# A change to a kernel

A Trainium2 kernel in Tile for eight cores. Each change is traced through the code before it is run; then its result is given, and at the end why.

## The inputs

From the reference program:

~~~python
D_MODEL = 1024
BATCH = 1
SEQ = 512
DEPTH = 1
N_META = 16
RET_HEADS = 4
RET_QK_DIM = D_MODEL // RET_HEADS
RET_WIDTH = 2 * D_MODEL
RET_V_DIM = RET_WIDTH // RET_HEADS
RET_CHUNK = 64
GLA_HEADS = 4
GLA_K_DIM = (D_MODEL // 2) // GLA_HEADS
GLA_WIDTH = D_MODEL
GLA_V_DIM = GLA_WIDTH // GLA_HEADS
GLA_GATE_RANK = 16
GLA_GATE_TAU = 16.0
GLA_CHUNK = 16
ROPE_BASE = 10000.0
EPS = 1e-6
IN_SIZES = (RET_HEADS * RET_QK_DIM, RET_HEADS * RET_QK_DIM, RET_WIDTH, RET_WIDTH,
            GLA_HEADS * GLA_K_DIM, GLA_HEADS * GLA_K_DIM, GLA_WIDTH, GLA_WIDTH,
            GLA_GATE_RANK, D_MODEL, D_MODEL)
IN_COLS = sum(IN_SIZES)
kernel_name = "hybrid_retention_gla_gated_merge"
_drawn_inputs = setup_float32
def setup_float32(seed: int = 0) -> dict:
    key = jax.random.key(0)
    ks = jax.random.split(key, 12)
    f = jnp.float32
    gk_dim = GLA_HEADS * GLA_K_DIM
    return {
        "x": jax.random.normal(ks[0], (BATCH, SEQ, D_MODEL), f),
        "meta_tokens": jax.random.normal(ks[1], (N_META, D_MODEL), f),
        "norm_gain": 1.0 + 0.02 * jax.random.normal(ks[2], (DEPTH, D_MODEL), f),
        "w_in": jax.random.normal(ks[3], (DEPTH, D_MODEL, IN_COLS), f) * D_MODEL ** -0.5,
        "w_gate_up": jax.random.normal(ks[4], (DEPTH, GLA_GATE_RANK, gk_dim), f) * GLA_GATE_RANK ** -0.5,
        "b_gate": 0.01 * jax.random.normal(ks[5], (DEPTH, gk_dim), f),
        "ret_norm_gain": 1.0 + 0.02 * jax.random.normal(ks[6], (DEPTH, RET_WIDTH), f),
        "gla_norm_gain": 1.0 + 0.02 * jax.random.normal(ks[7], (DEPTH, GLA_WIDTH), f),
        "w_branch_ret": jax.random.normal(ks[8], (DEPTH, RET_WIDTH, D_MODEL), f) * RET_WIDTH ** -0.5,
        "w_branch_gla": jax.random.normal(ks[9], (DEPTH, GLA_WIDTH, D_MODEL), f) * GLA_WIDTH ** -0.5,
        "w_out": jax.random.normal(ks[10], (DEPTH, D_MODEL, D_MODEL), f) * D_MODEL ** -0.5,
        "final_norm_gain": 1.0 + 0.02 * jax.random.normal(ks[11], (D_MODEL,), f),
    }
def setup_float32(seed=0):
    import zlib
    import numpy as np
    out = dict(_drawn_inputs(seed))
    spreads = {}
    factors = {'norm_gain': 3.193,
     'b_gate': 29.745,
     'ret_norm_gain': 31.427,
     'gla_norm_gain': 32.69,
     'final_norm_gain': 7.984}
    for name, (base, spread) in spreads.items():
        noise = np.random.default_rng([zlib.crc32(name.encode()), seed]).standard_normal(out[name].shape)
        drawn = base * np.exp(spread * noise) if base else spread * noise
        out[name] = __import__('jax').numpy.asarray(drawn.astype(out[name].dtype))
    for name, factor in factors.items():
        out[name] = (out[name] * factor).astype(out[name].dtype)
    return out
def setup_inputs():
    return {k: jnp.asarray(v).astype(jnp.bfloat16) for k, v in setup_float32(0).items()}
~~~

## The kernel

This version passes the check below. Parts that the changes do not touch are left out, as marked.

~~~python
import numpy as np
from concourse import bass, mybir
from concourse.libnrt import PhysicalAddress, TRN2_NUM_CORES_PER_NODE, get_dma_mask_from_physical, logical_to_physical_core_id
from concourse.kernels.custom_comms.operand import DstId, remote_transfer
BF = mybir.dt.bfloat16
F32 = mybir.dt.float32
ACT = mybir.ActivationFunctionType
ALU = mybir.AluOpType
EPS = 1e-6
GROUPS = [list(range(8))]
XR = 128
RW = 512 - XR
SW = 1024
GW = 256 + XR
def input_shard_spec():
    return {}
def rope_tables():
    half = 128
# ... lines 19 to 22 left out
    dec = np.zeros((4, 128, 10), np.float32)
# ... lines 24 to 33 left out
def body(tc, ins, outs):
# ... lines 35 to 39 left out
    cs_d = nc.inline_tensor(cs_np.astype(ml_dtypes.bfloat16), name="rope_cs")
# ... lines 41 to 45 left out
    with tc.sbuf_pool(name="const", bufs=1) as const, tc.sbuf_pool(name="main", bufs=1) as main, \
            tc.sbuf_pool(name="w2", bufs=1) as w2p, tc.sbuf_pool(name="pre", bufs=1) as pre, \
            tc.sbuf_pool(name="s2", bufs=1) as S2, tc.psum_pool(name="p2a", bufs=1) as P2A:
        xt = main.tile([128, 5, 1024], BF, name="xt")
        gain8 = const.tile([8, 128], BF, name="gain8")
        quadm = const.tile([128, 128], F32, name="quadm")
        w1 = main.tile([128, 8, 512], BF, name="w1")
        def w_src(col, n, k0=0, k1=8):
            return w_in[0, 128 * k0:128 * k1, bass.ds(col, n)].rearrange("(k p) c -> p k c", p=128)
        warm = const.tile([128, 512], BF, name="warm")
        neghalf = const.tile([128, 5], F32, name="neghalf")
        ident = const.tile([128, 128], BF, name="ident")
# ... lines 58 to 64 stand in the diff
        nc.vector.memset(warm[:], 0.0)
        nc.vector.memset(neghalf[:], -0.5)
        nc.vector.memset(ones[:], 1.0)
        nc.vector.memset(ss[:], 1.0)
        nc.vector.memset(xt[0:32, 4, :], 0.0)
        nc.gpsimd.memset(ident[:], 1.0)
        nc.gpsimd.affine_select(ident[:], ident[:], pattern=[[1, 128]], compare_op=ALU.is_equal, fill=0.0, base=0, channel_multiplier=-1)
        warmup(17, 256)
        nc.sync.dma_start(out=xt[:, 0, :], in_=x[0, 0:128, :])
        nc.scalar.dma_start(out=xt[:, 1, :], in_=x[0, 128:256, :])
        nc.scalar.dma_start(out=gain8[:], in_=ins["norm_gain"][0, :].rearrange("(k p) -> k p", p=128))
        nc.scalar.activation(fr_w[:], neghalf[:, 0:1], ACT.Square)
        pid = nc.partition_id()
        col1 = nc.s_assert_within(pid * 512 + (pid // 4) * 5136 + 2048, 2048, 2048 + 7 * 512 + 5136)
        nc.sync.dma_start(out=w1[:, 0:4, :], in_=w_src(col1, 512, 0, 4))
        nc.sync.dma_start(out=w1[:, 4:8, :], in_=w_src(col1, 512, 4, 8))
        trim = const.tile([128, 128], BF, name="trim")
        gainT = const.tile([128, 8], F32, name="gainT")
# ... lines 83 to 86 left out
        hg = pid % 4
# ... lines 88 to 92 left out
        dec = const.tile([128, 10], F32, name="dec")
        hg = nc.s_assert_within(hg, 0, 3)
# ... lines 95 to 103 left out
        def U(k, c0=0, c1=512):
            return uTa[:, k, c0:c1] if k < KS else uTb[:, k - KS, c0:c1]
        def UM(k, n=32):
            return uMa[:, k, 0:n] if k < KS else uMb[:, k - KS, 0:n]
        stage = main.tile([128, 4, SW], BF, name="stage")
        recv = main.tile([64, 8, SW], BF, name="recv")
        allf = [main.tile([128, 8, 256], BF, name=f"allf{i}") for i in range(2)]
        w2 = main.tile([128, 8, max(RW, GW)], BF, name="w2")
        v5 = main.tile([128, 5, 512], BF, name="v5")
        S5 = main.tile([128, 5, 512], BF, name="S5")
        G4 = xt[:, 0:4, 0:512]
        hgain = main.tile([128, 512], BF, name="hgain")
        wr = w2p.tile([128, 16, 1024], BF, name="wr")
        wg2 = w2p.tile([128, 8, 1024], BF, name="wg2")
        wo = w2p.tile([128, 8, 1024], BF, name="wo")
        xres = [main.tile([128, 256], BF, name=f"xres{i}") for i in range(2)]
        fgain = main.tile([128, 256], BF, name="fgain")
        R = main.tile([128, 5], F32, name="R")
        R2 = main.tile([128, 5], F32, name="R2")
        Rh = main.tile([128, 5], F32, name="Rh")
        Rs = main.tile([128, 4], F32, name="Rs")
        Rd = main.tile([128, 4], F32, name="Rd")
        nRd = main.tile([128, 1], F32, name="nRd")
        Rd2 = main.tile([128, 4], F32, name="Rd2")
# ... lines 128 to 130 left out
                pta = P.tile([128, KS, 128], BF, name="ps")
                ptb = P.tile([128, 8 - KS, 128], BF, name="ps")
            else:
                pt = P2A.tile([128, 8, 32], BF, name="pt0")
# ... lines 135 to 141 left out
        def sumsq(t):
            n = 128 if t < 4 else 32
            if t in (0, 2):
                sq = pre.tile([128, 1024], BF, name="sqd")
                nc.vector.tensor_tensor_reduce(sq[:n], xt[:n, t, :], xt[:n, t, :], 1.0 / 1024, 0.0, ALU.mult, ALU.add, ss[:n, t:t + 1])
            else:
                sq = pre.tile([128, 1024], BF, name="sqa")
                nc.scalar.activation(sq[:n], xt[:n, t, :], ACT.Square, scale=1.0 / 32, accum_out=ss[:n, t:t + 1])
        def rstd_a(a, b):
            nc.vector.tensor_scalar(R[:, a:b], ss[:, a:b], EPS, None, ALU.add)
            nc.gpsimd.tensor_tensor(R[:, a:b], R[:, a:b], neghalf[:, a:b], ALU.pow)
        def rstd_b(a, b):
            nc.vector.tensor_tensor(R2[:, a:b], R[:, a:b], R[:, a:b], ALU.mult)
        def load_k(dst, name, q):
            nc.sync.dma_start(out=dst[:, 4 * q:4 * q + 4, :], in_=ins[name][0, 512 * q:512 * q + 512, :].rearrange("(k p) c -> p k c", p=128))
        def load_phase2():
            nc.sync.dma_start(out=fgain[:], in_=ins["final_norm_gain"][:].rearrange("(g f) -> g f", g=4).unsqueeze(1).to_broadcast([4, 32, 256]))
            for X in range(2):
                for cg in range(4):
                    src = x[0, 256 * X:256 * X + 256, 256 * cg:256 * cg + 256].rearrange("(l c) f -> c l f", c=8)[bass.ds(pid, 1)]
                    nc.sync.dma_start(out=xres[X][32 * cg:32 * cg + 32, :], in_=src.rearrange("o l f -> (o l) f"))
            load_k(wg2, "w_branch_gla", 0)
            load_k(wg2, "w_branch_gla", 1)
            for q in range(3):
                load_k(wr, "w_branch_ret", q)
        def load_wo(q):
            nc.sync.dma_start(out=wo[:, 2 * q:2 * q + 2, :], in_=ins["w_out"][0, 256 * q:256 * q + 256, :].rearrange("(k p) c -> p k c", p=128))
        def proj512(P, ts, w, mid=None):
            pss = [P.tile([128, 512], F32, name="ps") for t in ts]
            for hf in range(2):
                for i, (ps, t) in enumerate(zip(pss, ts)):
                    for k in range(4 * hf, 4 * hf + 4):
                        nc.tensor.matmul(ps[:], U(k, 128 * t, 128 * t + 128), w[:, k, :], start=k == 0, stop=k == 7, skip_group_check=True)
                if hf == 0 and mid is not None:
                    mid()
            return pss
        def proj_first(P, w, early):
            pss = [P.tile([128, 512], F32, name="ps") for t in range(2)]
# ... lines 180 to 199 left out
        def ret_g(P, B, t):
            ps = P.tile([128, 512], F32, name="ps")
            for k in range(8):
                nc.tensor.matmul(ps[:, 0:RW], U(k, 128 * t, 128 * t + 128), w2[:, k, 0:RW], start=k == 0, stop=k == 7)
            sg = B.tile([128, RW], BF, name="sg")
            nc.scalar.activation(sg[:], ps[:, 0:RW], ACT.Silu, scale=R[:, t:t + 1])
            (nc.vector if t < 3 else nc.gpsimd).tensor_tensor(G4[:, t, 0:RW], sg[:], hgain[:, 0:RW], ALU.mult)
        def av_mm(P, t):
            ps = P.tile([128, 512], F32, name="ps")
# ... lines 209 to 221 left out
        def ret_av(P, B, t):
            ps = av_mm(P, t)
            mv, rs = av_stat(B, t, ps)
            av_out(B, t, ps, mv, rs)
        def av_out(B, t, ps, mv, rs):
            on = B.tile([128, 512], BF, name="on")
# ... lines 228 to 249 left out
            ps = P.tile([128, 512], F32, name="ps")
# ... lines 251 to 263 left out
        def gla_av(P, B, t):
# ... lines 265 to 271 left out
            ps = P.tile([128, 512], F32, name="ps")
# ... lines 273 to 276 left out
            nc.scalar.activation(junk[:], ps[:, 0:256], ACT.Square, scale=Rs[:, t:t + 1], accum_out=so[:])
            og = B.tile([128, 256], BF, name="og")
            nc.vector.tensor_scalar(so[:], so[:], EPS, None, ALU.add)
            nc.gpsimd.tensor_tensor(so[:], so[:], neghalf[:, 0:1], ALU.pow)
            nc.vector.tensor_tensor(og[:], ps[:, 0:256], G4[:, t, 0:256], ALU.mult)
            nc.vector.tensor_scalar(stage[:, t, 0:256], og[:], so[:], R[:, t:t + 1], ALU.mult, ALU.mult)
        def meta_v(ps, w, n):
            for kk in range(2):
                for j in range(4):
                    nc.tensor.matmul(ps[32 * j:32 * j + 32, 0:n], UM(2 * j + kk), w[:, 2 * j + kk, 0:n],
                                     start=kk == 0, stop=kk == 1, skip_group_check=True)
        with tc.collective(replica_groups=GROUPS, shared_outs=[recv[:], allf[0][:], allf[1][:]], sems=4) as cc:
            def a2a(t, c0, c1):
                cc.remote_dma_broadcast_einops(recv[16 * t:16 * t + 16, :, c0:c1], stage[:, t, c0:c1],
                                               remote_sem=cc.sems[t // 2], rearrange="R (r S) f -> S r R f")
            def a2a_early(t):
                a2a(t, 512, 1024)
            def a2a_late(t):
# ... lines 295 to 412 stand in the diff
                        wgk = A.tile([128, 8, 128], BF, name="wgk")
                        nc.sync.dma_start(out=wgk[:], in_=w_src(6656 + g * 128, 128))
                        wgq = A.tile([128, 8, 128], BF, name="wgq")
                        nc.sync.dma_start(out=wgq[:], in_=w_src(6144 + g * 128, 128))
                        wgv = A.tile([128, 8, 256], BF, name="wgv")
                        nc.sync.dma_start(out=wgv[:], in_=w_src(7168 + g * 256, 256))
                        nc.sync.dma_start(out=w2[:, :, 0:256], in_=w_src(8192 + g * 256, 256))
# ... lines 420 to 430 stand in the diff
                        tms = []
                        for t in range(2):
                            tm = B.tile([128, 512], BF, name="tm")
                            nc.scalar.activation(tm[:], pv[t][:], ACT.Tanh, scale=Rh[:, t:t + 1])
                            tms.append(tm)
                        nc.vector.tensor_scalar(nbg[:], bg16[:], -1.0, None, ALU.mult)
                        nc.vector.tensor_scalar(Rh[:, 2:4], R[:, 2:4], 0.5, None, ALU.mult)
                        nc.vector.tensor_scalar(Rs[:], R[:, 0:4], 1.0 / 16, None, ALU.mult)
                        dumm = A.tile([128, 1], F32, name="dumm")
                        nc.scalar.activation(dumm[:], neghalf[:, 0:1], ACT.Softplus)
                        pl = P.tile([128, 5, 16], F32, name="ps")
                        for t in range(5):
                            for k in range(8):
                                lhs = U(k, 128 * t, 128 * t + 128) if t < 4 else UM(k)
                                n = 128 if t < 4 else 32
                                nc.tensor.matmul(pl[0:n, t, :], lhs, wlr[:, k, :], start=k == 0, stop=k == 7, skip_group_check=True)
                        gln = A.tile([128, 5, 16], BF, name="gln")
                        nc.vector.tensor_tensor(gln[:, 0:4, :], pl[:, 0:4, :], R[:, 0:4].unsqueeze(2).to_broadcast([128, 4, 16]), ALU.mult)
# ... lines 449 to 451 left out
                        pk = P.tile([128, 512], F32, name="ps")
                        for k in range(8):
                            nc.tensor.matmul(pk[:], wgk[:, k, :], U(k), start=k == 0, stop=k == 7)
                        pgl = P.tile([16, 544], BF, name="ps")
# ... lines 456 to 460 left out
                        pm = P2A.tile([128, 32], F32, name="pt0")
# ... lines 462 to 464 left out
                        pq = P.tile([128, 512], F32, name="ps")
# ... lines 466 to 477 left out
                        psz = P.tile([128, 512], F32, name="ps")
                        nc.tensor.matmul(psz[:], wup[:], glrT[:, 16:528], start=True, stop=True)
                        pm = P2A.tile([128, 32], F32, name="pt0")
# ... lines 481 to 542 left out
                            ps = P.tile([128, 512], F32, name="ps")
# ... lines 544 to 569 left out
                        pg = [gla_gp(P, 0), gla_gp(P, 1)]
# ... lines 571 to 580 left out
                        ps = P.tile([128, 512], F32, name="ps")
                        nc.tensor.matmul(ps[:], kmr[:].rearrange("p a b -> p (a b)"), qm[:], start=True, stop=True)
                        nc.scalar.copy(Sm, ps[:])
                        ps = P.tile([128, 512], F32, name="ps")
# ... lines 585 to 587 left out
                        ps = P.tile([128, 512], F32, name="ps")
                        for m in range(2):
                            nc.tensor.matmul(ps[:, 256 * m:256 * m + 256], kl[512][:, 128 * m:128 * m + 128], ql[512][:, 256:512], start=True, stop=True, skip_group_check=True)
                        gla_ge(B, 0, pg[0])
                        gla_ge(B, 1, pg[1])
                        nc.vector.tensor_copy(S5[:, 2, :], ps[:])
                        gla_av(P, B, 0)
                        gla_av(P, B, 1)
                        gla_me(B, 2, pm2[0])
                        a2a_late(0)
                        a2a_late(1)
                        nc.gpsimd.memset(wr[0:1, 12, 0:1], 0.0)
                        load_k(wr, "w_branch_ret", 3)
                        a2a_early(2)
                        gla_m(P, B, (3,))
                        a2a_early(3)
                        gla_ge(B, 2, gla_gp(P, 2))
                        gla_av(P, B, 2)
                        a2a_late(2)
# ... lines 607 to 757 stand in the diff
~~~

## The check

Each version is built for the chip and then run in the instruction-level simulator with its race detector on. The run must end, and the outputs must be finite and agree with the reference within bounds. A version can fail by a data race, a semaphore race, a deadlock, NaN or inf, wrong values, a read of memory that it has not written, or a refusal by the build. The simulator fills memory that was never written with NaN and refuses most reads of bytes that still belong to an earlier tile. Tile gives a tile its slot at its first write; tiles of one tag take their slots in the order in which the code first writes them, while other ready work may be reordered; a deadlock over slots is found when the kernel is built.

## Change 1, to the kernel above

~~~diff
--- before.py
+++ after.py
@@ -58,7 +58,7 @@
         ones = const.tile([128, 1], F32, name="ones")
         ss = main.tile([128, 5], F32, name="ss")
         pa = P2A.tile([128, 512], F32, name="pa")
-        def warmup(n, w=512):
+        def warmup(n, w=512, pa=pa):
             for _ in range(n):
                 nc.tensor.matmul(pa[:, 0:w], warm[:, 0:128], warm[:, 0:w], start=True, stop=True)
         fr_w = const.tile([128, 1], F32, name="fr_w")
@@ -295,118 +295,165 @@
                 a2a(t, 0, 512)
             def a2a_wait(X):
                 cc.wait_inc(cc.sems[X], 64, acquire=[recv[32 * X:32 * X + 32]])
-            with tc.sbuf_pool(name="ph1", bufs=2) as B, tc.psum_pool(name="p1", bufs=6) as P:
-                def prologue():
-                    pgn = P.tile([128, 8], BF, name="ps")
-                    nc.tensor.transpose(pgn[:], gain8[:], ident[0:8, 0:8])
-                    nc.vector.tensor_copy(gainT[:], pgn[:])
-                    xpose(P, 0)
-                    warmup(2)
-                    xpose(P, 1)
-                    warmup(2)
-                    sumsq(0)
-                    sumsq(1)
-                    nc.gpsimd.memset(trim[:], 1.0)
-                    nc.gpsimd.affine_select(trim[:], trim[:], pattern=[[1, 128]], compare_op=ALU.is_ge, fill=0.0, base=0, channel_multiplier=-1)
-                with tc.If(pid < 4) as cmp:
-                    h = nc.s_assert_within(pid, 0, 3)
-                    with tc.sbuf_pool(name="ra", bufs=1) as A:
-                        wk = A.tile([128, 8, 256], BF, name="wk")
-                        nc.sync.dma_start(out=wk[:], in_=w_src(1024 + h * 256, 256))
-                        wq = A.tile([128, 8, 256], BF, name="wq")
-                        nc.sync.dma_start(out=wq[:], in_=w_src(h * 256, 256))
-                        tk = A.tile([128, 2, 528], BF, name="tk")
-                        nc.sync.dma_start(out=tk[:], in_=cs_d[:, :, :])
-                        nc.sync.dma_start(out=w2[:, :, 0:256], in_=w_src(4096 + h * 512, 256))
-                        nc.sync.dma_start(out=w2[:, :, 256:RW], in_=w_src(4096 + h * 512 + 256, RW - 256))
-                        nc.sync.dma_start(out=hgain[:], in_=ins["ret_norm_gain"][0:1, bass.ds(h * 512, 512)].to_broadcast([128, 512]))
-                        load_phase2()
-                        prologue()
-                        kTm = A.tile([128, 2, 4, 32], BF, name="kTm")
-                        nc.gpsimd.memset(kTm[:], 0.0)
-                        vs = A.tile([128, 5], F32, name="vs")
-                        pv = proj_first(P, w1, False)
-                        rstd_b(0, 2)
-                        nc.vector.tensor_tensor(vs[:, 0:2], R2[:, 0:2], dec[:, 5:7], ALU.mult)
-                        nc.vector.tensor_scalar(v5[:, 0, :], pv[0][:], vs[:, 0:1], None, ALU.mult)
-                        nc.scalar.mul(v5[:, 1, :], pv[1][:], vs[:, 1:2])
-                        rstd_a(2, 5)
-                        rstd_b(2, 5)
-                        nc.vector.tensor_tensor(vs[:, 2:4], R2[:, 2:4], dec[:, 7:9], ALU.mult)
-                        pv = proj512(P, (2, 3), w1)
-                        nc.vector.tensor_scalar(v5[:, 2, :], pv[0][:], vs[:, 2:3], None, ALU.mult)
-                        nc.scalar.mul(v5[:, 3, :], pv[1][:], vs[:, 3:4])
-                        psm = P.tile([128, 512], F32, name="ps")
-                        meta_v(psm, w1, 512)
-                        nc.vector.tensor_tensor(Rd[:], R[:, 0:4], dec[:, 0:4], ALU.mult)
-                        nc.vector.tensor_tensor(Rd2[:], Rd[:], Rd[:], ALU.mult)
-                        nc.vector.tensor_scalar(nRd[:], Rd[:, 0:1], -1.0, None, ALU.mult)
-                        for t in range(4):
-                            nc.gpsimd.tensor_copy(G4[:, t, RW:512], hgain[:, RW:512])
-                        nc.gpsimd.memset(stage[:, :, 512:SW], 0.0)
-                        for t in range(4):
-                            a2a_early(t)
-                        kT = A.tile([128, 2, 528], BF, name="kT")
-                        qT = A.tile([128, 2, 512], BF, name="qT")
-                        for (w, dst, tab, meta) in ((wk, kT, tk, True), (wq, qT, tk[:, :, 16:528], False)):
-                            n = 528 if meta else 512
-                            raw = A.tile([128, 2, 528], BF, name="raw%d" % meta)
-                            for half in range(2):
-                                if meta and half == 1:
-                                    pm = P2A.tile([128, 32], F32, name="pt0")
-                                    nc.tensor.matmul(pm[:, 0:1], quadm[0:32, :], R2[0:32, 4:5], start=True, stop=True)
-                                    nc.vector.tensor_scalar(vs[:, 4:5], pm[:, 0:1], 1024.0, dec[:, 9:10], ALU.mult, ALU.mult)
-                                    nc.vector.tensor_scalar(v5[:, 4, :], psm[:], vs[:, 4:5], None, ALU.mult)
-                                ps = P.tile([128, 512], F32, name="ps")
-                                for k in range(8):
-                                    nc.tensor.matmul(ps[:], w[:, k, half * 128:half * 128 + 128], U(k), start=k == 0, stop=k == 7)
-                                nc.scalar.copy(raw[:, half, n - 512:n], ps[:])
-                                if meta:
-                                    pm = P2A.tile([128, 32], F32, name="pt0")
-                                    for k in range(8):
-                                        nc.tensor.matmul(pm[:, 0:16], w[:, k, half * 128:half * 128 + 128], UM(k, 16), start=k == 0, stop=k == 7)
-                                    nc.vector.tensor_copy(raw[:, half, 0:16], pm[:, 0:16])
-                            mc = A.tile([128, 2, 528], BF, name="mc%d" % meta)
-                            ms = A.tile([128, 2, 528], BF, name="ms%d" % meta)
-                            nc.vector.tensor_tensor(mc[:, :, 0:n], raw[:, :, 0:n], tab[:, 0:1, :].to_broadcast([128, 2, n]), ALU.mult)
-                            nc.vector.tensor_tensor(ms[:, :, 0:n], raw[:, :, 0:n], tab[:, 1:2, :].to_broadcast([128, 2, n]), ALU.mult)
-                            nc.vector.tensor_tensor(dst[:, 0, :], mc[:, 0, 0:n], ms[:, 1, 0:n], ALU.subtract)
-                            nc.vector.tensor_tensor(dst[:, 1, :], mc[:, 1, 0:n], ms[:, 0, 0:n], ALU.add)
-                            if meta:
-                                nc.vector.tensor_copy(kTm[:, :, :, 0:16], kT[:, :, 0:16].unsqueeze(2).to_broadcast([128, 2, 4, 16]))
-                        ret_g(P, B, 0)
-                        ret_g(P, B, 1)
-                        def scores(J):
-                            n = 512 - 128 * J
-                            ps = P.tile([128, 512], F32, name="ps")
-                            for half in range(2):
-                                nc.tensor.matmul(ps[:, 0:n], kT[:, half, 16 + 128 * J:144 + 128 * J], qT[:, half, 128 * J:512], start=half == 0, stop=half == 1)
-                            nc.vector.tensor_tensor(S5[:, J, 128 * J:128 * J + 128], ps[:, 0:128], trim[:], ALU.mult)
-                            if J < 3:
-                                nc.scalar.copy(S5[:, J, 128 * J + 128:512], ps[:, 128:n])
-                        scores(0)
-                        ps = P.tile([128, 512], F32, name="ps")
-                        for half in range(2):
-                            nc.tensor.matmul(ps[:], kTm[:, half].rearrange("p a b -> p (a b)"), qT[:, half, :], start=half == 0, stop=half == 1)
-                        nc.scalar.copy(S5[:, 4, :], ps[:])
-                        scores(1)
-                        scores(2)
-                        ret_av01(P, B)
-                        scores(3)
-                        a2a_late(0)
-                        a2a_late(1)
-                        nc.gpsimd.memset(wr[0:1, 12, 0:1], 0.0)
-                        load_k(wr, "w_branch_ret", 3)
-                        ret_g(P, B, 2)
-                        ret_av(P, B, 2)
-                        a2a_late(2)
-                        ret_g(P, B, 3)
-                        ret_av(P, B, 3)
-                        ps = P.tile([128, 512], F32, name="ps")
-                        for _ in range(4):
-                            nc.tensor.matmul(ps[:], warm[:, 0:128], warm[:], start=True, stop=True)
-                        a2a_late(3)
-                with cmp.Else():
+            def prologue(P, pa):
+                pgn = P.tile([128, 8], BF, name="ps")
+                nc.tensor.transpose(pgn[:], gain8[:], ident[0:8, 0:8])
+                nc.vector.tensor_copy(gainT[:], pgn[:])
+                xpose(P, 0)
+                warmup(2, pa=pa)
+                xpose(P, 1)
+                warmup(2, pa=pa)
+                sumsq(0)
+                sumsq(1)
+                nc.gpsimd.memset(trim[:], 1.0)
+                nc.gpsimd.affine_select(trim[:], trim[:], pattern=[[1, 128]], compare_op=ALU.is_ge, fill=0.0, base=0, channel_multiplier=-1)
+            fins = [S2.tile([128, 256], BF, name=f"fin{X}") for X in range(2)]
+            def phase2(P2):
+                SRC = [(4 + j // 2, j % 2) for j in range(8)] + [(hh, b) for hh in range(4) for b in range(4)]
+                WK = [("g", j) for j in range(8)] + [("r", k) for k in range(16)]
+                gts = [S2.tile([128, 2, 256], BF, name=f"gt{X}") for X in range(2)]
+                oTs = [S2.tile([128, 24, 32], BF, name=f"oT{X}") for X in range(2)]
+                ptp = {(0, 8): (P2A, "pt0"), (8, 16): (P2A, "pa"), (16, 24): (P2, "pt2")}
+                pbr = [P2.tile([128, 256], F32, name=f"pb{X}") for X in range(2)]
+                pbg = {}
+                epst = S2.tile([128, 1], F32, name="epst")
+                dum2 = S2.tile([128, 1], F32, name="dum2")
+                nc.gpsimd.memset(epst[:], EPS)
+                def rxv(X):
+                    return recv[32 * X:32 * X + 32]
+                def gate(X):
+                    pg = P2.tile([128, 2, 256], F32, name="po")
+                    idx = ident[32 * X:32 * X + 32, 32 * X:32 * X + 32]
+                    for i in range(2):
+                        for cg in range(4):
+                            nc.tensor.matmul(pg[32 * cg:32 * cg + 32, i, :], idx, rxv(X)[:, 4 + cg // 2 + 2 * i, 512 + 256 * (cg % 2):768 + 256 * (cg % 2)],
+                                             start=True, stop=True, skip_group_check=True)
+                    nc.scalar.copy(gts[X][:], pg[:])
+                def gate_mul(X, eng):
+                    rx = rxv(X)
+                    eng.tensor_tensor(rx[:, 0:4, RW:512], rx[:, 0:4, RW:512], rx[:, 4:8, 256:GW], ALU.mult)
+                def trans(X, a, b, eng):
+                    idx = ident[32 * X:32 * X + 32, 32 * X:32 * X + 32]
+                    pool, nm = ptp[(a, b)]
+                    pt = pool.tile([128, b - a, 32], BF, name=nm)
+                    for j in range(a, b):
+                        s, blk = SRC[j]
+                        nc.tensor.transpose(pt[:, j - a, :], rxv(X)[:, s, 128 * blk:128 * blk + 128], idx)
+                    if eng is nc.scalar:
+                        eng.copy(oTs[X][:, a:b, :], pt[:])
+                    else:
+                        eng.tensor_copy(oTs[X][:, a:b, :], pt[:])
+                def branch(X, a, b):
+                    if a == 0:
+                        pbg[X] = P2.tile([128, 256], F32, name="pbg")
+                    for j in range(a, b):
+                        kind, k = WK[j]
+                        w, dst = (wg2, pbg[X]) if kind == "g" else (wr, pbr[X])
+                        first, last = j in (0, 8), j in (7, 23)
+                        for cg in range(4):
+                            nc.tensor.matmul(dst[32 * cg:32 * cg + 32, :], oTs[X][:, j, :], w[:, k, 256 * cg:256 * cg + 256],
+                                             start=first, stop=last, skip_group_check=True)
+                def merge_g(X):
+                    mm = S2.tile([128, 2, 256], BF, name=f"mm{X}")
+                    nc.vector.tensor_tensor(mm[:, 1, :], pbg[X][:], gts[X][:, 1, :], ALU.mult)
+                    return mm
+                def merge_rt(X, mm):
+                    for q in range(2):
+                        c = slice(128 * q, 128 * q + 128)
+                        nc.vector.tensor_tensor(mm[:, 0, c], pbr[X][:, c], gts[X][:, 0, c], ALU.mult)
+                    mT = S2.tile([128, 2, 128], BF, name=f"mT{X}")
+                    pt = [P2.tile([128, 128], F32, name="pt3"), P2A.tile([128, 128], F32, name="pt0")]
+                    for i in (1, 0):
+                        for q in range(2):
+                            nc.tensor.matmul(pt[q][:], mm[:, i, 128 * q:128 * q + 128], ident[:], start=i == 1, stop=i == 0, skip_group_check=True)
+                    nc.scalar.copy(mT[:, 0, :], pt[0][:])
+                    nc.vector.tensor_copy(mT[:, 1, :], pt[1][:])
+                    return mT
+                def resid(X):
+                    po = P2.tile([128, 256], F32, name="po" if X == 0 else "pbg")
+                    nc.tensor.matmul(po[:], ident[:], xres[X][:], start=True, stop=False, skip_group_check=True)
+                    return po
+                def merge_b(X, mT, po):
+                    for k in (0, 2, 4, 6, 1, 3, 5, 7):
+                        for cg in range(4):
+                            nc.tensor.matmul(po[32 * cg:32 * cg + 32, :], mT[:, k % 2, 32 * (k // 2):32 * (k // 2) + 32], wo[:, k, 256 * cg:256 * cg + 256],
+                                             start=False, stop=k == 7, skip_group_check=True)
+                    hh = S2.tile([128, 256], BF, name="hh")
+                    fs = S2.tile([128, 1], F32, name=f"fs{X}")
+                    nc.scalar.activation(hh[:], po[:], ACT.Square, accum_out=fs[:])
+                    hg_ = S2.tile([128, 256], F32, name="hg")
+                    nc.vector.tensor_tensor(hg_[:], po[:], fgain[:], ALU.mult)
+                    return fs, hg_
+                def rnorm(X, fs):
+                    pf = P2.tile([128, 1], F32, name="pt2")
+                    nc.tensor.matmul(pf[:], quadm[:], fs[:], start=True, stop=True)
+                    fr = S2.tile([128, 1], F32, name=f"fr{X}")
+                    nc.scalar.activation(fr[:], pf[:], ACT.Sqrt, bias=epst[:])
+                    return fr
+                def final(X, hg_, fr):
+                    nc.vector.reciprocal(fr[:], fr[:])
+                    fin = fins[X]
+                    nc.vector.tensor_scalar(fin[:], hg_[:], fr[:], None, ALU.mult)
+                a2a_wait(0)
+                a2a_wait(1)
+                trans(0, 0, 8, nc.scalar)
+                gate_mul(0, nc.vector)
+                nc.vector.memset(wo[0:1, 0, 0:1], 0.0)
+                load_wo(0)
+                load_wo(1)
+                trans(0, 8, 16, nc.vector)
+                gate(0)
+                branch(0, 0, 8)
+                trans(0, 16, 24, nc.vector)
+                branch(0, 8, 16)
+                mm0 = merge_g(0)
+                trans(1, 0, 8, nc.scalar)
+                gate_mul(1, nc.vector)
+                nc.vector.memset(wo[0:1, 4, 0:1], 0.0)
+                load_wo(2)
+                load_wo(3)
+                trans(1, 8, 16, nc.vector)
+                gate(1)
+                branch(0, 16, 24)
+                trans(1, 16, 24, nc.scalar)
+                nc.scalar.activation(dum2[:], neghalf[:, 0:1], ACT.Sqrt, bias=ones[:], scale=0.0)
+                branch(1, 0, 8)
+                mT = merge_rt(0, mm0)
+                mm1 = merge_g(1)
+                po0 = resid(0)
+                branch(1, 8, 14)
+                fs0, hg0 = merge_b(0, mT, po0)
+                branch(1, 14, 18)
+                fr0 = rnorm(0, fs0)
+                branch(1, 18, 24)
+                po1 = resid(1)
+                mT = merge_rt(1, mm1)
+                final(0, hg0, fr0)
+                fs1, hg1 = merge_b(1, mT, po1)
+                fr1 = rnorm(1, fs1)
+                final(1, hg1, fr1)
+            def send(X):
+                node = TRN2_NUM_CORES_PER_NODE
+                for arm in tc.SwitchCoreId([mybir.EngineType.Pool], n=2 * node):
+                    base = arm.logical - arm.logical % 8
+                    ph = [logical_to_physical_core_id((base + r) % node, arm.node_id_4, trn_type="TRN2") for r in range(8)]
+                    rank = arm.logical % 8
+                    assert ph[rank] == arm.pa.phys
+                    masks = [get_dma_mask_from_physical(p, ph[0]) for p in ph]
+                    dst = PhysicalAddress.from_phys(ph[0])
+                    cc.remote_dma_fused([remote_transfer(
+                        dst_ids=[DstId(rid=dst.rid, pnc=dst.pnc)], dma_engine_mask=masks[rank],
+                        remote_sem=cc.sems[2 + X].sem, src=fins[X][:], dst=allf[X][:, rank, :])])
+                    if rank == 0:
+                        cc.wait_inc(cc.sems[2 + X], sum(bin(m).count("1") for m in masks), acquire=[allf[X][:]])
+            def store(X):
+                with tc.If(pid == 0):
+                    for g2 in range(2):
+                        eng = nc.sync if g2 == 0 else nc.scalar
+                        eng.dma_start(out=out[0, 256 * X:256 * X + 256, 512 * g2:512 * g2 + 512].rearrange("(l c) (g f) -> g l c f", c=8, g=2),
+                                      in_=allf[X][64 * g2:64 * g2 + 64, :, :])
+            with tc.If(pid >= 4) as cmp:
+                with tc.sbuf_pool(name="gB", bufs=2) as B, tc.psum_pool(name="gP", bufs=6) as P:
                     g = nc.s_assert_within(pid, 4, 7) - 4
                     with tc.sbuf_pool(name="ga", bufs=1) as A, tc.sbuf_pool(name="gb", bufs=2) as C:
                         nc.gpsimd.dma_start(out=tri_t[:], in_=tri_d[:, :].rearrange("p (a b) -> p a b", a=4))
@@ -420,11 +467,12 @@
                         nc.sync.dma_start(out=w2[:, :, 256:GW], in_=w_src(4096 + RW + g * 512, XR))
                         nc.sync.dma_start(out=hgain[:, 0:256], in_=ins["gla_norm_gain"][0:1, bass.ds(g * 256, 256)].to_broadcast([128, 256]))
                         load_phase2()
-                        prologue()
+                        pw = P2A.tile([128, 512], F32, name="pa")
+                        prologue(P, pw)
                         kmr = A.tile([128, 4, 32], BF, name="kmr")
                         nc.gpsimd.memset(kmr[:], 0.0)
                         nc.gpsimd.memset(Sd, 0.0)
-                        psS = pa[:].rearrange("p (a b) -> p a b", a=4)
+                        psS = pw[:].rearrange("p (a b) -> p a b", a=4)
                         pv = proj_first(P, w1, True)
                         nc.vector.tensor_scalar(Rh[:, 0:2], R[:, 0:2], 0.5, None, ALU.mult)
                         rstd_b(0, 5)
@@ -607,151 +655,108 @@
                         gla_ge(B, 3, gla_gp(P, 3))
                         gla_av(P, B, 3)
                         a2a_late(3)
-            with tc.psum_pool(name="p2", bufs=1) as P2:
-                SRC = [(4 + j // 2, j % 2) for j in range(8)] + [(hh, b) for hh in range(4) for b in range(4)]
-                WK = [("g", j) for j in range(8)] + [("r", k) for k in range(16)]
-                gts = [S2.tile([128, 2, 256], BF, name=f"gt{X}") for X in range(2)]
-                oTs = [S2.tile([128, 24, 32], BF, name=f"oT{X}") for X in range(2)]
-                ptp = {(0, 8): (P2A, "pt0"), (8, 16): (P2A, "pa"), (16, 24): (P2, "pt2")}
-                pbr = [P2.tile([128, 256], F32, name=f"pb{X}") for X in range(2)]
-                pbg = {}
-                epst = S2.tile([128, 1], F32, name="epst")
-                dum2 = S2.tile([128, 1], F32, name="dum2")
-                nc.gpsimd.memset(epst[:], EPS)
-                def rxv(X):
-                    return recv[32 * X:32 * X + 32]
-                def gate(X):
-                    pg = P2.tile([128, 2, 256], F32, name="po")
-                    idx = ident[32 * X:32 * X + 32, 32 * X:32 * X + 32]
-                    for i in range(2):
-                        for cg in range(4):
-                            nc.tensor.matmul(pg[32 * cg:32 * cg + 32, i, :], idx, rxv(X)[:, 4 + cg // 2 + 2 * i, 512 + 256 * (cg % 2):768 + 256 * (cg % 2)],
-                                             start=True, stop=True, skip_group_check=True)
-                    nc.scalar.copy(gts[X][:], pg[:])
-                def gate_mul(X, eng):
-                    rx = rxv(X)
-                    eng.tensor_tensor(rx[:, 0:4, RW:512], rx[:, 0:4, RW:512], rx[:, 4:8, 256:GW], ALU.mult)
-                def trans(X, a, b, eng):
-                    idx = ident[32 * X:32 * X + 32, 32 * X:32 * X + 32]
-                    pool, nm = ptp[(a, b)]
-                    pt = pool.tile([128, b - a, 32], BF, name=nm)
-                    for j in range(a, b):
-                        s, blk = SRC[j]
-                        nc.tensor.transpose(pt[:, j - a, :], rxv(X)[:, s, 128 * blk:128 * blk + 128], idx)
-                    if eng is nc.scalar:
-                        eng.copy(oTs[X][:, a:b, :], pt[:])
-                    else:
-                        eng.tensor_copy(oTs[X][:, a:b, :], pt[:])
-                def branch(X, a, b):
-                    if a == 0:
-                        pbg[X] = P2.tile([128, 256], F32, name="pbg")
-                    for j in range(a, b):
-                        kind, k = WK[j]
-                        w, dst = (wg2, pbg[X]) if kind == "g" else (wr, pbr[X])
-                        first, last = j in (0, 8), j in (7, 23)
-                        for cg in range(4):
-                            nc.tensor.matmul(dst[32 * cg:32 * cg + 32, :], oTs[X][:, j, :], w[:, k, 256 * cg:256 * cg + 256],
-                                             start=first, stop=last, skip_group_check=True)
-                def merge_g(X):
-                    mm = S2.tile([128, 2, 256], BF, name=f"mm{X}")
-                    nc.vector.tensor_tensor(mm[:, 1, :], pbg[X][:], gts[X][:, 1, :], ALU.mult)
-                    return mm
-                def merge_rt(X, mm):
-                    for q in range(2):
-                        c = slice(128 * q, 128 * q + 128)
-                        nc.vector.tensor_tensor(mm[:, 0, c], pbr[X][:, c], gts[X][:, 0, c], ALU.mult)
-                    mT = S2.tile([128, 2, 128], BF, name=f"mT{X}")
-                    pt = [P2.tile([128, 128], F32, name="pt3"), P2A.tile([128, 128], F32, name="pt0")]
-                    for i in (1, 0):
-                        for q in range(2):
-                            nc.tensor.matmul(pt[q][:], mm[:, i, 128 * q:128 * q + 128], ident[:], start=i == 1, stop=i == 0, skip_group_check=True)
-                    nc.scalar.copy(mT[:, 0, :], pt[0][:])
-                    nc.vector.tensor_copy(mT[:, 1, :], pt[1][:])
-                    return mT
-                def resid(X):
-                    po = P2.tile([128, 256], F32, name="po" if X == 0 else "pbg")
-                    nc.tensor.matmul(po[:], ident[:], xres[X][:], start=True, stop=False, skip_group_check=True)
-                    return po
-                def merge_b(X, mT, po):
-                    for k in (0, 2, 4, 6, 1, 3, 5, 7):
-                        for cg in range(4):
-                            nc.tensor.matmul(po[32 * cg:32 * cg + 32, :], mT[:, k % 2, 32 * (k // 2):32 * (k // 2) + 32], wo[:, k, 256 * cg:256 * cg + 256],
-                                             start=False, stop=k == 7, skip_group_check=True)
-                    hh = S2.tile([128, 256], BF, name="hh")
-                    fs = S2.tile([128, 1], F32, name=f"fs{X}")
-                    nc.scalar.activation(hh[:], po[:], ACT.Square, accum_out=fs[:])
-                    hg_ = S2.tile([128, 256], F32, name="hg")
-                    nc.vector.tensor_tensor(hg_[:], po[:], fgain[:], ALU.mult)
-                    return fs, hg_
-                def rnorm(X, fs):
-                    pf = P2.tile([128, 1], F32, name="pt2")
-                    nc.tensor.matmul(pf[:], quadm[:], fs[:], start=True, stop=True)
-                    fr = S2.tile([128, 1], F32, name=f"fr{X}")
-                    nc.scalar.activation(fr[:], pf[:], ACT.Sqrt, bias=epst[:])
-                    return fr
-                def final(X, hg_, fr):
-                    nc.vector.reciprocal(fr[:], fr[:])
-                    fin = S2.tile([128, 256], BF, name=f"fin{X}")
-                    nc.vector.tensor_scalar(fin[:], hg_[:], fr[:], None, ALU.mult)
-                    node = TRN2_NUM_CORES_PER_NODE
-                    for arm in tc.SwitchCoreId([mybir.EngineType.Pool], n=2 * node):
-                        base = arm.logical - arm.logical % 8
-                        ph = [logical_to_physical_core_id((base + r) % node, arm.node_id_4, trn_type="TRN2") for r in range(8)]
-                        rank = arm.logical % 8
-                        assert ph[rank] == arm.pa.phys
-                        masks = [get_dma_mask_from_physical(p, ph[0]) for p in ph]
-                        dst = PhysicalAddress.from_phys(ph[0])
-                        cc.remote_dma_fused([remote_transfer(
-                            dst_ids=[DstId(rid=dst.rid, pnc=dst.pnc)], dma_engine_mask=masks[rank],
-                            remote_sem=cc.sems[2 + X].sem, src=fin[:], dst=allf[X][:, rank, :])])
-                        if rank == 0:
-                            cc.wait_inc(cc.sems[2 + X], sum(bin(m).count("1") for m in masks), acquire=[allf[X][:]])
-                def store(X):
-                    with tc.If(pid == 0):
-                        for g2 in range(2):
-                            eng = nc.sync if g2 == 0 else nc.scalar
-                            eng.dma_start(out=out[0, 256 * X:256 * X + 256, 512 * g2:512 * g2 + 512].rearrange("(l c) (g f) -> g l c f", c=8, g=2),
-                                          in_=allf[X][64 * g2:64 * g2 + 64, :, :])
-                pw = P2.tile([128, 512], F32, name="pt3")
-                for _ in range(4):
-                    nc.tensor.matmul(pw[:], warm[:, 0:128], warm[:], start=True, stop=True)
-                a2a_wait(0)
-                a2a_wait(1)
-                trans(0, 0, 8, nc.scalar)
-                gate_mul(0, nc.vector)
-                nc.vector.memset(wo[0:1, 0, 0:1], 0.0)
-                load_wo(0)
-                load_wo(1)
-                trans(0, 8, 16, nc.vector)
-                gate(0)
-                branch(0, 0, 8)
-                trans(0, 16, 24, nc.vector)
-                branch(0, 8, 16)
-                mm0 = merge_g(0)
-                trans(1, 0, 8, nc.scalar)
-                gate_mul(1, nc.vector)
-                nc.vector.memset(wo[0:1, 4, 0:1], 0.0)
-                load_wo(2)
-                load_wo(3)
-                trans(1, 8, 16, nc.vector)
-                gate(1)
-                branch(0, 16, 24)
-                trans(1, 16, 24, nc.scalar)
-                nc.scalar.activation(dum2[:], neghalf[:, 0:1], ACT.Sqrt, bias=ones[:], scale=0.0)
-                branch(1, 0, 8)
-                mT = merge_rt(0, mm0)
-                mm1 = merge_g(1)
-                po0 = resid(0)
-                branch(1, 8, 14)
-                fs0, hg0 = merge_b(0, mT, po0)
-                branch(1, 14, 18)
-                fr0 = rnorm(0, fs0)
-                branch(1, 18, 24)
-                po1 = resid(1)
-                mT = merge_rt(1, mm1)
-                final(0, hg0, fr0)
-                fs1, hg1 = merge_b(1, mT, po1)
-                fr1 = rnorm(1, fs1)
-                store(0)
-                final(1, hg1, fr1)
-                store(1)
+                with tc.psum_pool(name="gP2", bufs=1) as P2:
+                    phase2(P2)
+            with cmp.Else():
+                with tc.sbuf_pool(name="rB", bufs=2) as B, tc.psum_pool(name="rP", bufs=6) as P:
+                    h = nc.s_assert_within(pid, 0, 3)
+                    with tc.sbuf_pool(name="ra", bufs=1) as A:
+                        wk = A.tile([128, 8, 256], BF, name="wk")
+                        nc.sync.dma_start(out=wk[:], in_=w_src(1024 + h * 256, 256))
+                        wq = A.tile([128, 8, 256], BF, name="wq")
+                        nc.sync.dma_start(out=wq[:], in_=w_src(h * 256, 256))
+                        tk = A.tile([128, 2, 528], BF, name="tk")
+                        nc.sync.dma_start(out=tk[:], in_=cs_d[:, :, :])
+                        nc.sync.dma_start(out=w2[:, :, 0:256], in_=w_src(4096 + h * 512, 256))
+                        nc.sync.dma_start(out=w2[:, :, 256:RW], in_=w_src(4096 + h * 512 + 256, RW - 256))
+                        nc.sync.dma_start(out=hgain[:], in_=ins["ret_norm_gain"][0:1, bass.ds(h * 512, 512)].to_broadcast([128, 512]))
+                        load_phase2()
+                        pw = P2A.tile([128, 512], F32, name="pa")
+                        prologue(P, pw)
+                        kTm = A.tile([128, 2, 4, 32], BF, name="kTm")
+                        nc.gpsimd.memset(kTm[:], 0.0)
+                        vs = A.tile([128, 5], F32, name="vs")
+                        pv = proj_first(P, w1, False)
+                        rstd_b(0, 2)
+                        nc.vector.tensor_tensor(vs[:, 0:2], R2[:, 0:2], dec[:, 5:7], ALU.mult)
+                        nc.vector.tensor_scalar(v5[:, 0, :], pv[0][:], vs[:, 0:1], None, ALU.mult)
+                        nc.scalar.mul(v5[:, 1, :], pv[1][:], vs[:, 1:2])
+                        rstd_a(2, 5)
+                        rstd_b(2, 5)
+                        nc.vector.tensor_tensor(vs[:, 2:4], R2[:, 2:4], dec[:, 7:9], ALU.mult)
+                        pv = proj512(P, (2, 3), w1)
+                        nc.vector.tensor_scalar(v5[:, 2, :], pv[0][:], vs[:, 2:3], None, ALU.mult)
+                        nc.scalar.mul(v5[:, 3, :], pv[1][:], vs[:, 3:4])
+                        psm = P.tile([128, 512], F32, name="ps")
+                        meta_v(psm, w1, 512)
+                        nc.vector.tensor_tensor(Rd[:], R[:, 0:4], dec[:, 0:4], ALU.mult)
+                        nc.vector.tensor_tensor(Rd2[:], Rd[:], Rd[:], ALU.mult)
+                        nc.vector.tensor_scalar(nRd[:], Rd[:, 0:1], -1.0, None, ALU.mult)
+                        for t in range(4):
+                            nc.gpsimd.tensor_copy(G4[:, t, RW:512], hgain[:, RW:512])
+                        nc.gpsimd.memset(stage[:, :, 512:SW], 0.0)
+                        for t in range(4):
+                            a2a_early(t)
+                        kT = A.tile([128, 2, 528], BF, name="kT")
+                        qT = A.tile([128, 2, 512], BF, name="qT")
+                        for (w, dst, tab, meta) in ((wk, kT, tk, True), (wq, qT, tk[:, :, 16:528], False)):
+                            n = 528 if meta else 512
+                            raw = A.tile([128, 2, 528], BF, name="raw%d" % meta)
+                            for half in range(2):
+                                if meta and half == 1:
+                                    pm = P2A.tile([128, 32], F32, name="pt0")
+                                    nc.tensor.matmul(pm[:, 0:1], quadm[0:32, :], R2[0:32, 4:5], start=True, stop=True)
+                                    nc.vector.tensor_scalar(vs[:, 4:5], pm[:, 0:1], 1024.0, dec[:, 9:10], ALU.mult, ALU.mult)
+                                    nc.vector.tensor_scalar(v5[:, 4, :], psm[:], vs[:, 4:5], None, ALU.mult)
+                                ps = P.tile([128, 512], F32, name="ps")
+                                for k in range(8):
+                                    nc.tensor.matmul(ps[:], w[:, k, half * 128:half * 128 + 128], U(k), start=k == 0, stop=k == 7)
+                                nc.scalar.copy(raw[:, half, n - 512:n], ps[:])
+                                if meta:
+                                    pm = P2A.tile([128, 32], F32, name="pt0")
+                                    for k in range(8):
+                                        nc.tensor.matmul(pm[:, 0:16], w[:, k, half * 128:half * 128 + 128], UM(k, 16), start=k == 0, stop=k == 7)
+                                    nc.vector.tensor_copy(raw[:, half, 0:16], pm[:, 0:16])
+                            mc = A.tile([128, 2, 528], BF, name="mc%d" % meta)
+                            ms = A.tile([128, 2, 528], BF, name="ms%d" % meta)
+                            nc.vector.tensor_tensor(mc[:, :, 0:n], raw[:, :, 0:n], tab[:, 0:1, :].to_broadcast([128, 2, n]), ALU.mult)
+                            nc.vector.tensor_tensor(ms[:, :, 0:n], raw[:, :, 0:n], tab[:, 1:2, :].to_broadcast([128, 2, n]), ALU.mult)
+                            nc.vector.tensor_tensor(dst[:, 0, :], mc[:, 0, 0:n], ms[:, 1, 0:n], ALU.subtract)
+                            nc.vector.tensor_tensor(dst[:, 1, :], mc[:, 1, 0:n], ms[:, 0, 0:n], ALU.add)
+                            if meta:
+                                nc.vector.tensor_copy(kTm[:, :, :, 0:16], kT[:, :, 0:16].unsqueeze(2).to_broadcast([128, 2, 4, 16]))
+                        ret_g(P, B, 0)
+                        ret_g(P, B, 1)
+                        def scores(J):
+                            n = 512 - 128 * J
+                            ps = P.tile([128, 512], F32, name="ps")
+                            for half in range(2):
+                                nc.tensor.matmul(ps[:, 0:n], kT[:, half, 16 + 128 * J:144 + 128 * J], qT[:, half, 128 * J:512], start=half == 0, stop=half == 1)
+                            nc.vector.tensor_tensor(S5[:, J, 128 * J:128 * J + 128], ps[:, 0:128], trim[:], ALU.mult)
+                            if J < 3:
+                                nc.scalar.copy(S5[:, J, 128 * J + 128:512], ps[:, 128:n])
+                        scores(0)
+                        ps = P.tile([128, 512], F32, name="ps")
+                        for half in range(2):
+                            nc.tensor.matmul(ps[:], kTm[:, half].rearrange("p a b -> p (a b)"), qT[:, half, :], start=half == 0, stop=half == 1)
+                        nc.scalar.copy(S5[:, 4, :], ps[:])
+                        scores(1)
+                        scores(2)
+                        ret_av01(P, B)
+                        scores(3)
+                        a2a_late(0)
+                        a2a_late(1)
+                        nc.gpsimd.memset(wr[0:1, 12, 0:1], 0.0)
+                        load_k(wr, "w_branch_ret", 3)
+                        ret_g(P, B, 2)
+                        ret_av(P, B, 2)
+                        a2a_late(2)
+                        ret_g(P, B, 3)
+                        ret_av(P, B, 3)
+                        a2a_late(3)
+                with tc.psum_pool(name="rP2", bufs=1) as P2:
+                    phase2(P2)
+            send(0)
+            store(0)
+            send(1)
+            store(1)
~~~

### Trace

1. Hunks in order.
 (a) `warmup` gains the default argument `pa=pa`.
 (b) `prologue(P, pa)` moves out of the pool block. `phase2(P2)` becomes a function. `fins` are two S2 tiles made before the branch. `send` is split from `final`, and `store`, already separate, moves out of the old phase 2. The branch flips to `pid >= 4`, with pools `gB`/`gP` (6 PSUM buffers), and the shared `ph1`/`p1` pools go.
 (c) The GLA arm gets `pw` under P2A tag `pa`, and `psS` becomes a view of it.
 (d) The old phase 2 goes. `gP2` is opened in the GLA arm. The retention arm moves to `cmp.Else()` with `rB`/`rP`/`rP2`, and two dummy matmul groups are dropped. The tail is `send(0)`, `store(0)`, `send(1)`, `store(1)`.

2. Branch flip and scope. Old: `tc.If(pid < 4)` retention, else GLA. New: `tc.If(pid >= 4)` GLA, else retention. Core 0 goes to Else with `h = pid` in 0..3; core 4 goes to If with `g = 0`; core 7 has `g = 3`. Both address ranges keep their asserts. The GLA lines keep their indentation: If at 12, pool at 16, `A` at 20, body at 24. `P` and `B` are bound in each arm before use. `with tc.psum_pool(name="gP2"...)` stands at 16 columns, so `gP` is closed before it opens but the If is not. Closed.

3. PSUM banks. P2A has tags `pa` and `pt0`, one buffer each: 2 banks. `gP` or `rP` takes tag `ps` times 6. The total is 8 banks of 2 KiB, exactly PSUM's size in the Trainium skill's PSUM page. P2 tags are `pt2`, `pb0`, `pb1`, `po`, `pbg`, `pt3`: 6, again 8 in all. `gP` and `gP2` never coexist within an arm; nor do `gP2` and `rP`. It fits with nothing spare. SBUF does not visibly grow: `fin0` and `fin1` already lived in S2, and the former shared B pool is divided between exclusive arms.

4. Tag `pa`, traced by slot. The outer `pa` is first written by `warmup(17, 256)`. Then an arm calls `pw = P2A.tile(..., name="pa")`, which is first written by `warmup(2, pa=pa)` in `prologue`. That write needs the outer `pa` free. Is the outer `pa` touched later? In the printed arms the calls pass `pw`, and `psS = pw[:].rearrange(...)` replaces the old view. So its last printed access is before the If. The third holder is `trans(0, 8, 16, nc.vector)`, the fourth `trans(1, 8, 16, ...)`.
 In the GLA arm `psS` belongs to work written before `a2a_late(3)`, so its readers come before `trans` and `pw` can be released. In the retention arm `pw` is only written by warmups. This is also why the new tile is needed: an outer `pa` used in both arms would still be live when the first arm's `trans` asks for its slot.
 Lines 180 to 199 and 481 to 569 are left out; a call of plain `warmup` or a use of `pa` there would keep the outer tile alive. No printed line does this.

5. Tag `pt0`. Each arm writes the `pt0` tile of `xpose` and its `pm` tiles, then `trans(0,0,8)`, `trans(1,0,8)`, and the second element of `pt` in `merge_rt(0)` and `merge_rt(1)`. The `trans` and `merge_rt` holders are each evacuated by a copy of what their own matmuls wrote: `trans(0,0,8)` by `eng.copy(oTs[X][:, a:b, :], pt[:])`, `merge_rt` by `nc.vector.tensor_copy(mT[:, 1, :], pt[1][:])`. The chain has no cycle.

6. P2 tags. `po`: gate(0), gate(1), resid(0). `pbg`: branch(0,0,8), branch(1,0,8), resid(1). The third `pbg` holder needs `merge_g(1)` done, which stands earlier in the order. `pt2`: two `trans`, then two `rnorm`. `pt3`: the removed dummy `pw` no longer precedes `merge_rt`. Nothing read that dummy, nor the removed `ps` dummy in the retention arm, so no reader is left without data. S2 tag `hg`: hg0 is read by `final(0, hg0, fr0)`, written before `merge_b(1, ...)` takes the slot. Closed.

7. S2 tiles in two arms. `phase2` is traced twice, so `gt0`, `oT0`, `mm0` and others are requested twice under one-buffer tags. The second request comes after all readers of the first, since `phase2` returns only the side effect in `fins`. `pre` tags `sqd` and `sqa` have the same shape across arms and are likewise consumed within an arm.

8. `fins`. Who writes the bytes `send` reads? `nc.vector.tensor_scalar(fin[:], hg_[:], fr[:], ...)` with `fin = fins[X]` covers all [128, 256] in either arm, and every core takes one arm. The Tile objects are common to both arms, so the read `src=fins[X][:]` after the If depends on those writes by name. `fgain`, `xres` and `wr` are already written inside arms; their readers have now moved inside too, under the same names.

9. Accumulation. `resid` starts with `start=True` over all 128 partitions and 256 columns, and `merge_b` continues with `start=False`, `stop=k == 7`. In `branch`, four column groups write different 32-partition quadrants; `start` at j = 0 or 8 clears bits per bank and quadrant by the PSUM page, so groups do not clear each other. `pbg` and `pb` are separate banks. In `merge_rt`, `pt[0]` and `pt[1]` are also separate banks. Unchanged sums.

10. Waits inside arms. Could `a2a_wait(0)` be placed ahead of the sends it needs? Previously the end of the If separated them; now they share an arm. The sends name `recv[16 * t:16 * t + 16, :, c0:c1]` as destination, and the wait names `acquire=[recv[32 * X:32 * X + 32]]`. For X = 0 the rows are 0..31, covering t = 0 and 1; for X = 1 rows 32..63, t = 2 and 3. Overlapping rows order the wait after this core's matching sends, if the collective records both as accesses.
 Supposing `a2a_wait(0)` rises above `a2a_late(2)`: every core has by then sent t = 0 and 1, or will without needing data from a peer, so the wait ends. `a2a_wait(1)` follows all sends of t = 2 and 3. No cycle between cores.

11. Wait counts. `cc.wait_inc(cc.sems[X], 64, ...)` is traced in both arms, but each core executes one, and each sender still issues early and late for t = 0..3. Would the builder add the two arms together, so that the Else waits for 128? The printed `send` has `wait_inc` in `if rank == 0` of a switch with `n=2 * node` arms, so waits in exclusive arms are an existing form; however, only one such arm is exercised by eight cores, so this does not settle how an Else arm counts. That accounting is not shown and the Trainium skill does not say. It remains the open risk, and would be a hang.

12. `gate_mul` writes `recv` rows 32X..32X+31 after `a2a_wait(X)`, and `trans` and `gate` read those rows. Row 0..31 changes cannot meet arrivals for t = 2 and 3, which land in rows 32..63. Columns RW..511 of slots 0..3 are read by `trans(X, 8, 16)` and `trans(X, 16, 24)` after the multiplication, in code order and with tracked accesses.

13. Tail. `send(0)` precedes `store(0)`; on rank 0 the wait acquires `allf[0]`, and `store(0)` reads it. The same holds for X = 1 on `sems[3]`. Both transfers use different destinations and semaphores, so moving `send(0)` after the whole branch only delays it. `wo` is touched by `memset` and then filled by `load_wo(0..3)`, covering k = 0..7, before `merge_b` reads it.

14. Weighing. No printed line leads to a failure. The riskiest new access is each arm's `pw` on the one `pa` slot; `warmup(2, pa=pa)` and `psS = pw[:]...` close it by ending the outer tile's printed use before the branch. The residue is step 11's counting and unseen uses of the outer `pa`, both of which would show as a deadlock. The forecast is that the version passes.

Verdict before the run: it passes the check (chance of passing: 66 in 100).

### Result

The version passed the check.

## Why change 1 passed

A near version deadlocked:

~~~text
concourse.bass_interp.DeadlockException: Deadlock detected!
Tile pa_792 (needed by I-793, InstMatmult from kernel.py::341) is waiting for a slot of tag 'pa' (without tag= or offset=, a tile's tag is its name) of pool 'p2a' (bufs=1); all of that tag's slots are held by pa_123.
If the tiles on a line above must be live at the same time, raise bufs= for their tag or give some of them another tag.
Core 0, ins I-794, InstMatmult from kernel.py::341 deadlocked waiting for instruction I-793, InstMatmult from kernel.py::341 to start in instruction I-794
[cut]
~~~

From that version to this one:

~~~diff
--- before.py
+++ after.py
@@ -59,5 +59,5 @@
         ss = main.tile([128, 5], F32, name="ss")
         pa = P2A.tile([128, 512], F32, name="pa")
-        def warmup(n, w=512):
+        def warmup(n, w=512, pa=pa):
             for _ in range(n):
                 nc.tensor.matmul(pa[:, 0:w], warm[:, 0:128], warm[:, 0:w], start=True, stop=True)
@@ -296,12 +296,12 @@
             def a2a_wait(X):
                 cc.wait_inc(cc.sems[X], 64, acquire=[recv[32 * X:32 * X + 32]])
-            def prologue(P):
+            def prologue(P, pa):
                 pgn = P.tile([128, 8], BF, name="ps")
                 nc.tensor.transpose(pgn[:], gain8[:], ident[0:8, 0:8])
                 nc.vector.tensor_copy(gainT[:], pgn[:])
                 xpose(P, 0)
-                warmup(2)
+                warmup(2, pa=pa)
                 xpose(P, 1)
-                warmup(2)
+                warmup(2, pa=pa)
                 sumsq(0)
                 sumsq(1)
@@ -468,9 +468,10 @@
                         nc.sync.dma_start(out=hgain[:, 0:256], in_=ins["gla_norm_gain"][0:1, bass.ds(g * 256, 256)].to_broadcast([128, 256]))
                         load_phase2()
-                        prologue(P)
+                        pw = P2A.tile([128, 512], F32, name="pa")
+                        prologue(P, pw)
                         kmr = A.tile([128, 4, 32], BF, name="kmr")
                         nc.gpsimd.memset(kmr[:], 0.0)
                         nc.gpsimd.memset(Sd, 0.0)
-                        psS = pa[:].rearrange("p (a b) -> p a b", a=4)
+                        psS = pw[:].rearrange("p (a b) -> p a b", a=4)
                         pv = proj_first(P, w1, True)
                         nc.vector.tensor_scalar(Rh[:, 0:2], R[:, 0:2], 0.5, None, ALU.mult)
@@ -671,5 +672,6 @@
                         nc.sync.dma_start(out=hgain[:], in_=ins["ret_norm_gain"][0:1, bass.ds(h * 512, 512)].to_broadcast([128, 512]))
                         load_phase2()
-                        prologue(P)
+                        pw = P2A.tile([128, 512], F32, name="pa")
+                        prologue(P, pw)
                         kTm = A.tile([128, 2, 4, 32], BF, name="kTm")
                         nc.gpsimd.memset(kTm[:], 0.0)
~~~

The place most likely to break was the single slot of tag `pa` in `P2A` (`bufs=1`). Change 1 moves phase 2 into both arms, so `trans(0, 8, 16, nc.vector)`, which takes `(8, 16): (P2A, "pa")`, needs that slot inside the first arm.

In the near version both arms' `prologue(P)` called `warmup(2)`, which writes the outer `pa`. The retention arm comes second in the code, so the outer tile's last use stood after the first arm's `trans`. The message reports the resulting wait: `pa_792`, needed by I-793, waits while all slots "are held by pa_123". The matmul it names is the `nc.tensor.transpose(pt[:, j - a, :], ...)` inside `trans`.

The passing version writes `pw = P2A.tile([128, 512], F32, name="pa")` in each arm and passes it to `prologue(P, pw)`. `psS` becomes a view of `pw`. The outer `pa` then ends with `warmup(17, 256)` ahead of the `If`, and each later holder ends before the next one's first write.

The deciding rule comes from the message and the check: one slot, given at first write, in code order. The kernel before the change was safe because phase 2 stood after both arms. The deadlock is found while building, so no program reached a chip.

The trace in hindsight. Step 4 decided it: it gave the right cause and named the fault of the near version, "an outer `pa` used in both arms would still be live". It rested on left-out lines for any further use of `pa` and for the readers of `psS`; the pass settles both.

Where step 10 says "Overlapping rows order the wait after this core's matching sends", it leaves out that `cc.wait_inc` here executes nothing and holds no engine; later reads and writes of `recv` wait for the count. Its finding of no hang stands.

Step 11 is wrong in "each core executes one": the call only announces a count. Its doubt of 128 was left open. Each arm announces 64, and dependents inside an arm wait for that arm's own count. The pass agrees.

To carry over. When code that requests a one-buffer tag is moved from after an If into its arms, check that each holder of that tag from before the If has its last use ahead of the If; otherwise give each arm its own tile.
